# Convolution-GLU feed-forward stage: Strassen weight-sum chain moved from PSUM to SBUF, deeper product buffering in PSUM, shallower staging tiles and reworked load/store slots

A Trainium2 kernel in Tile, reviewed for correctness before it was run.

## The reference

~~~python
import math
import jax, jax.numpy as jnp
from jax import lax
import numpy as np
D_MODEL = 2048
BATCH = 1
SEQ = 512
DEPTH = 1
MIX_WIDTH = D_MODEL
ATTN_WIDTH = MIX_WIDTH // 2
SSM_WIDTH = MIX_WIDTH - ATTN_WIDTH
ATTN_HEAD_DIM = 128
ATTN_HEADS = ATTN_WIDTH // ATTN_HEAD_DIM
MOBA_BLOCK = 256
MOBA_TOPK = 3
Q_CHUNK = 32
SSM_HEAD_DIM = 64
SSM_HEADS = SSM_WIDTH // SSM_HEAD_DIM
SSM_GROUPS = 2
SSM_HEADS_PER_GROUP = SSM_HEADS // SSM_GROUPS
SSM_STATE = 128
SSM_CONV = 4
SSD_CHUNK = 128
XBC_WIDTH = SSM_WIDTH + 2 * SSM_GROUPS * SSM_STATE
IN_COLS = 3 * ATTN_WIDTH + SSM_WIDTH + XBC_WIDTH + SSM_HEADS
SPLIT_POINTS = (ATTN_WIDTH, 2 * ATTN_WIDTH, 3 * ATTN_WIDTH,
                3 * ATTN_WIDTH + SSM_WIDTH, 3 * ATTN_WIDTH + SSM_WIDTH + XBC_WIDTH)
D_FF = 5632
FFN_CONV = 3
EPS = 1e-6
kernel_name = "hymba_moba_ssd_convglu"
def rms_norm(x, w):
    xf = x.astype(jnp.float32)
    y = xf * lax.rsqrt(jnp.mean(xf * xf, axis=-1, keepdims=True) + EPS)
    return (y * w.astype(jnp.float32)).astype(x.dtype)
def causal_dwconv(u, w, bias):
    k_width = w.shape[0]
    s = u.shape[1]
    up = jnp.pad(u, ((0, 0), (k_width - 1, 0), (0, 0)))
    out = bias + up[:, 0:s] * w[0]
    for j in range(1, k_width):
        out = out + up[:, j:j + s] * w[j]
    return out
def moba_attention(q, k, v):
    b, h, s, dh = q.shape
    nb = -(-s // MOBA_BLOCK)
    pad = nb * MOBA_BLOCK - s
    kb = jnp.pad(k, ((0, 0), (0, 0), (0, pad), (0, 0))).reshape(b, h, nb, MOBA_BLOCK, dh)
    vb = jnp.pad(v, ((0, 0), (0, 0), (0, pad), (0, 0))).reshape(b, h, nb, MOBA_BLOCK, dh)
    k_mean = jnp.mean(kb, axis=3)
    n_sel = min(MOBA_TOPK, nb - 1)
    scale = dh ** -0.5
    blk_ids = jnp.arange(nb, dtype=jnp.int32)
    key_off = jnp.arange(MOBA_BLOCK, dtype=jnp.int32)
    gather_blocks = jax.vmap(jax.vmap(lambda blocks, idx: blocks[idx]))
    nq = s // Q_CHUNK
    q_chunks = q.reshape(b, h, nq, Q_CHUNK, dh).transpose(2, 0, 1, 3, 4)
    def chunk_attend(args):
        qc, c = args
        q_pos = c * Q_CHUNK + jnp.arange(Q_CHUNK, dtype=jnp.int32)
        own = (c * Q_CHUNK) // MOBA_BLOCK
        k_own = lax.dynamic_index_in_dim(kb, own, axis=2, keepdims=False)
        v_own = lax.dynamic_index_in_dim(vb, own, axis=2, keepdims=False)
        k_pos = own * MOBA_BLOCK + key_off
        s_own = jnp.einsum('bhqd,bhkd->bhqk', qc, k_own).astype(jnp.float32) * scale
        s_own = jnp.where(k_pos[None, :] <= q_pos[:, None], s_own, -jnp.inf)
        if n_sel == 0:
            p_own = jax.nn.softmax(s_own, axis=-1).astype(v.dtype)
            return jnp.einsum('bhqk,bhkd->bhqd', p_own, v_own)
        gate = jnp.einsum('bhqd,bhnd->bhqn', qc, k_mean).astype(jnp.float32)
        gate = jnp.where(blk_ids < own, gate, -jnp.inf)
        _, sel = lax.top_k(gate, n_sel)
        valid = sel < own
        k_sel = gather_blocks(kb, sel)
        v_sel = gather_blocks(vb, sel)
        s_sel = jnp.einsum('bhqd,bhqjkd->bhqjk', qc, k_sel).astype(jnp.float32) * scale
        s_sel = jnp.where(valid[..., None], s_sel, -jnp.inf).reshape(b, h, Q_CHUNK, n_sel * MOBA_BLOCK)
        p = jax.nn.softmax(jnp.concatenate([s_sel, s_own], axis=-1), axis=-1).astype(v.dtype)
        p_sel = p[..., :n_sel * MOBA_BLOCK].reshape(b, h, Q_CHUNK, n_sel, MOBA_BLOCK)
        p_own = p[..., n_sel * MOBA_BLOCK:]
        return (jnp.einsum('bhqjk,bhqjkd->bhqd', p_sel, v_sel)
                + jnp.einsum('bhqk,bhkd->bhqd', p_own, v_own))
    out = lax.map(chunk_attend, (q_chunks, jnp.arange(nq, dtype=jnp.int32)))
    return out.transpose(1, 2, 0, 3, 4).reshape(b, h, s, dh)
def ssd_chunked_scan(xs, dt, a, bm, cm):
    b, s, g, r, p = xs.shape
    n = bm.shape[-1]
    nc = s // SSD_CHUNK
    L = SSD_CHUNK
    log_a = (dt * a).reshape(b, nc, L, g, r).transpose(0, 3, 4, 1, 2)
    xdt = (xs * dt[..., None]).reshape(b, nc, L, g, r, p)
    bc = bm.reshape(b, nc, L, g, n)
    cc = cm.reshape(b, nc, L, g, n)
    a_cum = jnp.cumsum(log_a, axis=-1)
    tril = jnp.tril(jnp.ones((L, L), dtype=bool))
    seg = a_cum[..., :, None] - a_cum[..., None, :]
    decay = jnp.where(tril, jnp.exp(jnp.where(tril, seg, 0.0)), 0.0)
    cb = jnp.einsum('bclgn,bcsgn->bgcls', cc, bc)
    y_diag = jnp.einsum('bgrcls,bcsgrp->bclgrp', cb[:, :, None] * decay, xdt)
    decay_to_end = jnp.exp(a_cum[..., -1:] - a_cum)
    chunk_states = jnp.einsum('bclgn,bgrcl,bclgrp->cbgrpn', bc, decay_to_end, xdt)
    chunk_decay = jnp.exp(a_cum[..., -1]).transpose(3, 0, 1, 2)
    def carry_state(h, inputs):
        st, dec = inputs
        return h * dec[..., None, None] + st, h
    h0 = jnp.zeros((b, g, r, p, n), xs.dtype)
    _, h_in = lax.scan(carry_state, h0, (chunk_states, chunk_decay))
    y_off = jnp.einsum('bclgn,cbgrpn,bgrcl->bclgrp', cc, h_in, jnp.exp(a_cum))
    return (y_diag + y_off).reshape(b, s, g, r, p)
def hybrid_layer(x, norm1_w, w_in, q_norm_w, k_norm_w, ssm_conv_w, ssm_conv_b, dt_bias, a_log,
                 d_skip, ssm_norm_w, w_out, norm2_w, w_up, ffn_conv_w, ffn_conv_b, w_down):
    b, s, _ = x.shape
    h = rms_norm(x, norm1_w)
    proj = h @ w_in
    q, k, v, z, xbc, dt_raw = jnp.split(proj, SPLIT_POINTS, axis=-1)
    q = rms_norm(q.reshape(b, s, ATTN_HEADS, ATTN_HEAD_DIM), q_norm_w).transpose(0, 2, 1, 3)
    k = rms_norm(k.reshape(b, s, ATTN_HEADS, ATTN_HEAD_DIM), k_norm_w).transpose(0, 2, 1, 3)
    v = v.reshape(b, s, ATTN_HEADS, ATTN_HEAD_DIM).transpose(0, 2, 1, 3)
    attn = moba_attention(q, k, v).transpose(0, 2, 1, 3).reshape(b, s, ATTN_WIDTH)
    xbc = jax.nn.silu(causal_dwconv(xbc, ssm_conv_w, ssm_conv_b))
    xs, bm, cm = jnp.split(xbc, (SSM_WIDTH, SSM_WIDTH + SSM_GROUPS * SSM_STATE), axis=-1)
    xs = xs.astype(jnp.float32).reshape(b, s, SSM_GROUPS, SSM_HEADS_PER_GROUP, SSM_HEAD_DIM)
    bm = bm.astype(jnp.float32).reshape(b, s, SSM_GROUPS, SSM_STATE)
    cm = cm.astype(jnp.float32).reshape(b, s, SSM_GROUPS, SSM_STATE)
    dt = jax.nn.softplus(dt_raw.astype(jnp.float32) + dt_bias.astype(jnp.float32))
    dt = dt.reshape(b, s, SSM_GROUPS, SSM_HEADS_PER_GROUP)
    a = -jnp.exp(a_log.astype(jnp.float32)).reshape(SSM_GROUPS, SSM_HEADS_PER_GROUP)
    y = ssd_chunked_scan(xs, dt, a, bm, cm)
    y = y + d_skip.astype(jnp.float32).reshape(SSM_GROUPS, SSM_HEADS_PER_GROUP)[:, :, None] * xs
    gate = jax.nn.silu(z.astype(jnp.float32)).reshape(b, s, SSM_GROUPS, SSM_HEADS_PER_GROUP * SSM_HEAD_DIM)
    y = y.reshape(b, s, SSM_GROUPS, SSM_HEADS_PER_GROUP * SSM_HEAD_DIM) * gate
    y = rms_norm(y, ssm_norm_w.reshape(SSM_GROUPS, SSM_HEADS_PER_GROUP * SSM_HEAD_DIM))
    ssm = y.reshape(b, s, SSM_WIDTH).astype(x.dtype)
    x = x + jnp.concatenate([attn, ssm], axis=-1) @ w_out
    h = rms_norm(x, norm2_w)
    u = causal_dwconv(h @ w_up, ffn_conv_w, ffn_conv_b)
    u_gate, u_val = jnp.split(u, 2, axis=-1)
    return x + (jax.nn.silu(u_gate) * u_val) @ w_down
def setup_inputs(seed: int = 0) -> dict:
    key = jax.random.key(seed)
    ks = jax.random.split(key, 17)
    def nrm(k, shape, scale):
        return jax.random.normal(k, shape, jnp.float32) * scale
    x = nrm(ks[0], (BATCH, SEQ, D_MODEL), 1.0)
    norm1_w = 1.0 + nrm(ks[1], (DEPTH, D_MODEL), 0.02)
    w_in = nrm(ks[2], (DEPTH, D_MODEL, IN_COLS), D_MODEL ** -0.5)
    q_norm_w = 1.0 + nrm(ks[3], (DEPTH, ATTN_HEAD_DIM), 0.02)
    k_norm_w = 1.0 + nrm(ks[4], (DEPTH, ATTN_HEAD_DIM), 0.02)
    ssm_conv_w = nrm(ks[5], (DEPTH, SSM_CONV, XBC_WIDTH), SSM_CONV ** -0.5)
    ssm_conv_b = nrm(ks[6], (DEPTH, XBC_WIDTH), 0.02)
    dt0 = jnp.exp(jax.random.uniform(ks[7], (DEPTH, SSM_HEADS), jnp.float32,
                                     minval=math.log(1e-3), maxval=math.log(1e-1)))
    dt_bias = dt0 + jnp.log(-jnp.expm1(-dt0))
    a_log = jnp.log(jax.random.uniform(ks[8], (DEPTH, SSM_HEADS), jnp.float32, minval=1.0, maxval=16.0))
    d_skip = 1.0 + nrm(ks[9], (DEPTH, SSM_HEADS), 0.1)
    ssm_norm_w = 1.0 + nrm(ks[10], (DEPTH, SSM_WIDTH), 0.02)
    w_out = nrm(ks[11], (DEPTH, MIX_WIDTH, D_MODEL), MIX_WIDTH ** -0.5)
    norm2_w = 1.0 + nrm(ks[12], (DEPTH, D_MODEL), 0.02)
    w_up = nrm(ks[13], (DEPTH, D_MODEL, 2 * D_FF), D_MODEL ** -0.5)
    ffn_conv_w = nrm(ks[14], (DEPTH, FFN_CONV, 2 * D_FF), FFN_CONV ** -0.5)
    ffn_conv_b = nrm(ks[15], (DEPTH, 2 * D_FF), 0.02)
    w_down = nrm(ks[16], (DEPTH, D_FF, D_MODEL), D_FF ** -0.5)
    return {"x": x, "norm1_w": norm1_w, "w_in": w_in, "q_norm_w": q_norm_w, "k_norm_w": k_norm_w,
            "ssm_conv_w": ssm_conv_w, "ssm_conv_b": ssm_conv_b, "dt_bias": dt_bias, "a_log": a_log,
            "d_skip": d_skip, "ssm_norm_w": ssm_norm_w, "w_out": w_out, "norm2_w": norm2_w,
            "w_up": w_up, "ffn_conv_w": ffn_conv_w, "ffn_conv_b": ffn_conv_b, "w_down": w_down}
def reference(x, norm1_w, w_in, q_norm_w, k_norm_w, ssm_conv_w, ssm_conv_b, dt_bias, a_log,
              d_skip, ssm_norm_w, w_out, norm2_w, w_up, ffn_conv_w, ffn_conv_b, w_down):
    for i in range(DEPTH):
        x = hybrid_layer(x, norm1_w[i], w_in[i], q_norm_w[i], k_norm_w[i], ssm_conv_w[i],
                         ssm_conv_b[i], dt_bias[i], a_log[i], d_skip[i], ssm_norm_w[i], w_out[i],
                         norm2_w[i], w_up[i], ffn_conv_w[i], ffn_conv_b[i], w_down[i])
    return x
_drawn_inputs = setup_inputs
def setup_inputs(seed=0):
    import zlib
    import numpy as np
    out = dict(_drawn_inputs(seed))
    spreads = {}
    factors = {'norm1_w': 2.95,
     'q_norm_w': 8.0,
     'k_norm_w': 8.0,
     'ssm_conv_b': 3.015,
     'ssm_norm_w': 4.67,
     'norm2_w': 4.558,
     'ffn_conv_b': 4.542,
     'd_skip': 24.324}
    for name, (base, spread) in spreads.items():
        noise = np.random.default_rng([zlib.crc32(name.encode()), seed]).standard_normal(out[name].shape)
        drawn = base * np.exp(spread * noise) if base else spread * noise
        out[name] = __import__('jax').numpy.asarray(drawn.astype(out[name].dtype))
    for name, factor in factors.items():
        out[name] = (out[name] * factor).astype(out[name].dtype)
    return out
~~~

## The kernel before

This version passed the check below.

Parts that the change does not touch are left out, as marked.

~~~python
import math
from contextlib import ExitStack
import concourse.bass as bass
import concourse.tile as tile
from concourse import mybir
from concourse._compat import with_exitstack
import concourse._compat as _compat
def _warn_once_fixed(msg, *args, **kwargs):
    kwargs.pop("level", None)
    pass
_compat.warn_once_per_call_stack = _warn_once_fixed
_compat.log.warn_once_per_call_stack = _warn_once_fixed
try:
    import concourse.bass as _b
    _b.log.warn_once_per_call_stack = _warn_once_fixed
except Exception:
    pass
F32 = mybir.dt.float32
F32R = mybir.dt.float32r
BF = mybir.dt.bfloat16
AF = mybir.ActivationFunctionType
OP = mybir.AluOpType
AX = mybir.AxisListType
D = 2048
S = 512
NK = D // 128
DH = 128
NH = 8
FF = 5632
NF = FF // 128
EPS = 1e-6
W_OFF, X_OFF, F_OFF = 20, 36, 4
HALF = 288
NEG = -1e30
# ... lines 35 to 39 left out
NPC = _n
_PC["fcw"], _PC["fcb"], NPF = 0, 264, 352
OT = [x for j in range(8) for x in (j, j + 8)]
PASSES = [(0, 7), (7, 8), (15, 7)]
KT1, KT3, K11, KT2, K21, K22, KT4 = range(7)
PLACE = [4, 5, 0, 6, 2, 3, 7]
KIND = {"P5": KT1, "P7": KT3, "P1": K11, "P6": KT2, "P2": K21, "P3": K22, "P4": KT4}
def plan():
    L = []
    def fm(c0):
        L.extend(("fm", c0, h) for h in range(2))
    XB = 4096
# ... lines 52 to 66 left out
OK_ORDER = list(range(8, 16)) + list(range(8))
def layout(x, norm1_w, w_in, q_norm_w, k_norm_w, ssm_conv_w, ssm_conv_b, dt_bias, a_log,
# ... lines 69 to 72 left out
    W = w_in[0].reshape(NK, 128, -1)
# ... lines 74 to 76 left out
    for kind, a, k in plan():
        if kind == "fm":
            wi.append(pack(W[k * 8:k * 8 + 8, :, a:a + 128]))
        elif kind == "wide":
            wi.append(pack(W[k:k + 2, :, a:a + 512]))
        elif kind == "v":
            wi.append(pack(W[k:k + 4, :, 2048 + a * 256:2048 + a * 256 + 256]))
        else:
            blk = W[k:k + 2]
            if a == 0:
                blk = np.concatenate([blk[:, :, 3072:3072 + 248], blk[:, :, 5632:5648]], axis=2)
            else:
                blk = blk[:, :, 3072 + 248:3072 + 512]
            wz.append(pack(blk))
    wi, wz = c(np.stack(wi)), c(np.stack(wz))
    Wo = w_out[0].reshape(NK, 128, NK, 128)
# ... lines 93 to 96 left out
    wu = c(Wu.transpose(4, 3, 0, 2, 1, 5).reshape(-1, 128, 1024))
    Wd = w_down[0].reshape(NF // 2, 2, 128, NK // 2, 2, 128)
    wds = [Wd[f:f + n].transpose(3, 4, 1, 2, 0, 5).reshape(NK // 2, 4, 128, n * 128) for f, n in PASSES]
    pp = np.zeros((128, NPC), x.dtype)
    pf = np.zeros((128, NPF), x.dtype)
# ... lines 102 to 115 left out
class Paced:
    def __init__(self, eng, key, clk):
        self.eng, self.key, self.clk = eng, key, clk
    def cost(self, name, out, args):
# ... lines 120 to 126 left out
        if self.key == "act":
            return 0.2 + 0.84 * n / 1000
        if self.key == "pool":
            return 0.5 + 0.17 * n
        if name in ("tensor_scalar", "tensor_copy"):
# ... lines 132 to 147 left out
def body(ctx, tc, xT, wi, wz, wo, wu, wd0, wd1, wd2, pp, pf, outT, dbg={}):
    nc = tc.nc
    clk = {"pe": 0.0, "act": 0.0, "dve": 0.0, "pool": 0.0, "last": ("pe", 0.0)}
    V, A_, T, G = (Paced(e, k, clk) for e, k in
                   ((nc.vector, "dve"), (nc.scalar, "act"), (nc.tensor, "pe"), (nc.gpsimd, "pool")))
    consts = ctx.enter_context(tc.tile_pool(name="consts", bufs=1))
    pstack = ExitStack()
    psum = pstack.enter_context(tc.tile_pool(name="psum", bufs=4, space=bass.MemoryType.PSUM))
    dram = ctx.enter_context(tc.tile_pool(name="scratch", bufs=1, space=bass.MemoryType.DRAM))
    ab, cw, work = ExitStack(), ExitStack(), ExitStack()
    wpool = ab.enter_context(tc.tile_pool(name="w", bufs=3))
    abp = ab.enter_context(tc.tile_pool(name="ab", bufs=1))
    cpool = cw.enter_context(tc.tile_pool(name="c", bufs=1, side="right"))
    wk = work.enter_context(tc.tile_pool(name="work", bufs=1, side="right"))
    ctx.enter_context(tc.manual_schedule())
    def acc_tile():
        return psum.tile([128, 512], F32, name="acc", bufs=5)
    def sm_tile():
        return psum.tile([128, 512], F32, name="sm", bufs=3)
    RW = 1024
    BEHIND = 2.5
# ... lines 169 to 171 left out
    def add_chunk(src, width, cuts, uses):
        ci = len(raw_q)
        raw_q.append((src, width))
        o = 0
        for w, u in zip(cuts, uses):
            pieces.append((ci, o, w, u))
            o += w
    raws, his, ready = {}, {}, {}
    def issue_dma(upto):
        while state["dma"] <= min(upto, len(raw_q) - 1):
            ci = state["dma"]
            src, width = raw_q[ci]
            r = wpool.tile([128, RW], F32, name="raw")
# ... lines 185 to 191 left out
    def issue_split(upto):
        while state["split"] <= min(upto, len(pieces) - 1):
# ... lines 194 to 196 left out
            h, l = (wpool.tile([128, 640], F32R, name=n)[:, W_OFF:] for n in ("hi", "lo"))
# ... lines 198 to 211 left out
    A, B = ([abp.tile([128, S + 64], F32R, name="%s%d" % (n, k))[:, X_OFF:X_OFF + S] for k in range(NK)]
            for n in "AB")
    C = [cpool.tile([128, S], F32, name=f"C{k}") for k in range(NK)]
    par = consts.tile([128, NPC], F32, name="par")
    identf = consts.tile([128, 128], F32, name="identf")
    identb = consts.tile([128, 128], BF, name="identb")
    tri = consts.tile([128, 128], F32, name="tri")
    ones = consts.tile([128, 128], F32, name="ones")
    maskb = consts.tile([128, 256], BF, name="maskb")
    rbc = consts.tile([128, S], F32, name="rbc")
    rstd = consts.tile([128, 4], F32, name="rstd")
    epsms = consts.tile([128, 4], F32, name="epsms")
    nhalf = consts.tile([128, 8], F32, name="nhalf")
    ebase = consts.tile([128, 1], F32, name="ebase")
    ea_log = consts.tile([128, 16], F32, name="ea_log")
# ... lines 227 to 229 left out
    def make_consts():
# ... lines 231 to 234 left out
        G.memset(identf, 1.0)
        G.affine_select(tri, tri, pattern=[[1, 128]], base=0, channel_multiplier=-1,
                        compare_op=OP.is_ge, fill=0.0)
        G.affine_select(identf, identf, pattern=[[1, 128]], base=0, channel_multiplier=-1,
                        compare_op=OP.is_equal, fill=0.0)
        V.tensor_copy(identb, identf)
# ... lines 241 to 262 left out
    def tmp():
        return wk.tile([128, 516], F32, name="t", bufs=5)
    u_t = wk.tile([128, 516], F32, name="u")
# ... lines 266 to 269 left out
    def step(e):
        clk["last"] = ("pe", clk["pe"])
        old = clk["pe"], clk["act"], clk["dve"], clk["pool"]
        e[3] = 0
        try:
            say = next(e[0])
        except StopIteration:
            if e in gens:
                gens.remove(e)
            return
        if old != (clk["pe"], clk["act"], clk["dve"], clk["pool"]):
            e[1] = max(clk[k] for k in ("pe", "act", "dve", "pool") if k != "pool" or clk[k] != old[3]) + 0.3
        if e not in gens:
            e[2] = e[2] or say == "soon"
            gens.append(e)
        elif say == "soon":
            e[2] = True
# ... lines 287 to 300 left out
    def ssm_group(g):
        return dict(xs=wk.tile([128, 4, 512], F32, name="xs"),
                    Bf=wk.tile([128, S], F32, name="Bf"), Bt=wk.tile([128, 4, 128], F32, name="Bt"),
                    Cf=wk.tile([128, S], F32, name="Cf"), sz=wk.tile([128, 4, 512], F32, name="sz"))
# ... lines 305 to 326 left out
    dtr = wk.tile([128, 4, 16], F32, name="dtr")
    loga = wk.tile([128, 4, 16], F32, name="loga")
    def g_dt():
# ... lines 330 to 332 left out
        xde = wk.tile([128, 512], F32, name="xde")
# ... lines 334 to 351 left out
    def g_ssm(g, sg):
# ... lines 353 to 355 left out
        acs = wk.tile([128, 4, 8], F32, name="acs")
        ex = wk.tile([128, 3, 4, 8], F32, name="ex")
        la = wk.tile([128, 4, 8], F32, name="la")
# ... lines 359 to 369 left out
        h = wk.tile([128, 512], F32, name="h")
        yield
        pr = sm_tile()
        T.transpose(pr[:32, :128], acs.rearrange("p a b -> p (a b)"), identf)
        row = wk.tile([32, 128], F32, name="row")
        V.tensor_copy(row, pr[:32, :128])
        drow = dram.tile([4, 8, 128], F32, name="drow%d" % g)
        nc.sync.dma_start(drow.rearrange("a b c -> (a b) c"), row)
# ... lines 378 to 386 left out
        for c in range(4):
            cs = slice(c * 128, (c + 1) * 128)
            E = [wk.tile([128, 4, 128], F32, name="E", bufs=2) for _ in range(2)]
# ... lines 390 to 399 left out
            xdt = wk.tile([128, 512], F32, name="xdt")
            xde = wk.tile([128, 512], F32, name="xde")
# ... lines 402 to 412 left out
            y = wk.tile([128, 512], F32, name="y")
# ... lines 414 to 421 left out
            if c < 3:
                ps = sm_tile()
                T.matmul(ps, sg["Bt"][:, c, :], xde, start=True, stop=True)
                if c == 0:
                    A_.activation(h, ps, AF.Copy)
                else:
                    V.tensor_tensor(hv(h), hv(h), bc(ex[:, 2, c, :]), op=OP.mult)
                    V.tensor_tensor(h, h, ps, op=OP.add)
            yield
            V.tensor_tensor(y, y, sg["sz"][:, c, :], op=OP.mult)
            t = tmp()[:, :S]
            ss = wk.tile([128, 1], F32, name="ss", bufs=2)
# ... lines 434 to 446 left out
    def g_q(acc, hd):
        qh = wk.tile([128, S], F32R, name="qh", bufs=2)
        ql = wk.tile([128, S], F32R, name="ql", bufs=2)
# ... lines 450 to 455 left out
        scq = wk.tile([128, 4], F32, name="scq", bufs=3)
# ... lines 457 to 463 left out
    def g_head(acc, hd):
        kt = wk.tile([128, S], F32, name="kt")
# ... lines 466 to 469 left out
        rk = wk.tile([128, 4], F32, name="rk", bufs=2)
# ... lines 471 to 480 left out
        kh = wk.tile([128, S], F32R, name="kh")
        kl = wk.tile([128, S], F32R, name="kl")
# ... lines 483 to 486 left out
        for half in range(2):
# ... lines 488 to 490 left out
            Pt = [wk.tile([128, 512], F32, name="P", bufs=2) for _ in range(nb_)]
            def pv(i):
                return Pt[i][:, :w] if half else Pt[0][:, i * 256:(i + 1) * 256]
            ps = [sm_tile() for _ in range(nb_)]
            def sv(i):
                return ps[i][:, :w] if half else ps[0][:, i * 256:(i + 1) * 256]
            mx = wk.tile([128, 2], F32, name="mx", bufs=2)
            sm = wk.tile([128, 2], F32, name="sum", bufs=2)
            nb = wk.tile([128, 2], F32, name="nb", bufs=2)
# ... lines 500 to 508 left out
            if not half:
                V.reduce_max(mx, ps[0].rearrange("p (a b) -> p a b", a=2), axis=AX.X)
            V.scalar_tensor_tensor(nb, mx, -1.0, hd["scq"][:, 2 * half:2 * half + 2], op0=OP.mult, op1=OP.mult)
            for i in range(2):
# ... lines 513 to 522 left out
            ph = wk.tile([128, 4, 256], F32R, name="PTh")
            pl = wk.tile([128, 4, 256], F32R, name="PTl")
# ... lines 525 to 548 left out
    def mm3(out, ah, al, bh, bl, first, last):
        T.matmul(out, ah, bh, start=first, stop=False)
        T.matmul(out, ah, bl, start=False, stop=False)
        T.matmul(out, al, bh, start=False, stop=last)
    def fm_uses(R, k0, nks, nk_tot, box, done):
        uses = []
        for nk in nks:
            def use(h, l, k0=k0, nk=nk):
                if k0 == 0:
                    box["acc"] = acc_tile()
                for kk in range(nk):
                    k = k0 + kk
                    rh, rl = R(k)
                    mm3(box["acc"], h[:, kk * 128:(kk + 1) * 128], l[:, kk * 128:(kk + 1) * 128], rh, rl,
                        k == 0, k == nk_tot - 1)
                if k0 + nk == nk_tot:
                    done(box["acc"])
            uses.append(use)
            k0 += nk
        return uses
    def wide_use(R, k, box, done, pre=None):
# ... lines 570 to 580 left out
        return use
    def tok_use(k0, nk, cols, box, done):
        pitch = HALF if cols == 264 else cols
        def use(h, l):
            if k0 == 0:
                box["acc"] = [acc_tile() for _ in range(4)]
            edge = k0 == 0 or k0 + nk == NK
            order = [(kk, t) for t in range(4) for kk in range(nk)] if edge else \
                    [(kk, t) for kk in range(nk) for t in range(4)]
            for kk, t in order:
                k = k0 + kk
                ts_ = slice(t * 128, (t + 1) * 128)
                cc = slice(kk * pitch, kk * pitch + cols)
# ... lines 594 to 600 left out
    XR = lambda k: (A[k], B[k])
# ... lines 602 to 610 left out
    def sq_x(k):
        t = ssq_box.pop(k)
        if k == 0:
            ssq_box["s"] = wk.tile([128, S], F32, name="y")
# ... lines 615 to 684 left out
    def add_pair(p):
        pr = {}
        hds = [{"i": 2 * p + i, "pair": pr} for i in range(2)]
        add_fm(lambda acc: spawn(g_q(acc, hds[0])))
        add_fm(lambda acc: spawn(g_head(acc, hds[0])))
        add_fm(lambda acc: spawn(g_q(acc, hds[1])))
        box, vb = {}, {}
        def v_done(t, acc):
            if t == 0:
                vb["v"] = (wk.tile([128, 4, 256], F32R, name="vh"), wk.tile([128, 4, 256], F32R, name="vl"))
# ... lines 695 to 698 left out
            if t == 3:
                pr["v"] = vb["v"]
        for k in range(0, NK, 4):
            add_chunk(next_src("v"), 1024, [512, 512],
# ... lines 703 to 715 left out
    wide(z1_done, lambda k: next_src("wide"), XR, tok=True)
    add_pair(2)
    add_pair(3)
    def split_mix(i):
        k = OK_ORDER[i]
        name = "ssm%d" % ((k - 8) // 4) if k >= 8 else "head%d" % k
        while name not in st:
            advance(True)
        dump("mix%d" % k, C[k])
        A_.activation(A[i], C[k], AF.Copy)
        V.tensor_tensor(B[i], C[k], A[i].bitcast(F32), op=OP.subtract)
    p2 = {}
    def phase2():
        while gens:
            advance(True)
        work.close()
        cw.close()
        p2["cmb"] = ctx.enter_context(tc.tile_pool(name="cmb", bufs=1, side="right"))
        p2["kinds"] = [None] * 7
        for t in (KT1, KT3, K11, KT2, K21):
            p2["kinds"][t] = cmb_tile(t)
        p2["pool"] = work.enter_context(tc.tile_pool(name="work2", bufs=1, side="right"))
        p2["ssq"] = rbc
    def cmb_tile(t):
        pool = p2["cmb"] if t < K22 else p2["cmb2"]
        c = pool.tile([128, 4096 + 64], F32R, name="cmb%d" % t)[:, F_OFF:F_OFF + 4096]
        return c.rearrange("p (a b c) -> p a b c", a=2, b=8)
    x2d = [dram.tile([128, S], F32, name="x2d%d" % j) for j in range(NK)]
    xd = dram.tile([128, 8, 2, 256], F32, name="xd")
    xin = {}
    def load_xin(i):
        xin[i] = p2["pool"].tile([128, S], F32, name="xin", bufs=5)
        nc.sync.dma_start(xin[i], xT[OT[i]])
    def sums(E, g, part=None):
        if part != 1:
            E.tensor_tensor(g[:, 4:6, :], g[:, 1:4:2, :], g[:, 0:2, :], op=OP.subtract)
        if part != 0:
            E.tensor_tensor(g[:, 6, :], g[:, 3, :], g[:, 4, :], op=OP.subtract)
            E.tensor_tensor(g[:, 7, :], g[:, 2, :], g[:, 6, :], op=OP.subtract)
    def square(t, i):
        if i == 0:
            A_.activation(p2["ssq"], t, AF.Square)
        else:
            q = p2["pool"].tile([128, S], F32, name="sq")
            A_.activation(q, t, AF.Square)
            V.tensor_tensor(p2["ssq"], p2["ssq"], q, op=OP.add)
    def g_x2(acc, i):
        if "pool" not in p2:
            phase2()
            for n in range(4):
                load_xin(n)
        j = OT[i]
        t = t_ = xin.pop(i)
        V.tensor_tensor(t, acc, t, op=OP.add)
        if i % 2 == 0:
            p2["g%d" % (i // 2)] = p2["pool"].tile([128, 8, 256], F32, name="gx", bufs=2)
        g = p2["g%d" % (i // 2)]
        yield
        dump("x2_%d" % j, t)
        o = 2 * (i % 2)
        A_.activation(g[:, o:o + 2, :].rearrange("p a b -> p (a b)"), t, AF.Copy, scale=pc("nw2", j))
        nc.sync.dma_start(x2d[j], t)
        if i + 4 < NK:
            load_xin(i + 4)
        if i % 2 == 0:
            square(t, i)
            return
        yield
        for n, ts in enumerate(((KT1, K11), (KT2, K21, KT3))):
            sums(V, g, n)
            for t in ts:
                o = p2["kinds"][t][:, :, i // 2, :]
                A_.activation(o[:, 0], g[:, PLACE[t], :], AF.Copy)
                V.tensor_tensor(o[:, 1], g[:, PLACE[t], :], o[:, 0].bitcast(F32), op=OP.subtract)
        nc.sync.dma_start(xd[:, i // 2], g[:, 3:8:4, :])
        square(t_, i)
    last_acc = []
    MR = lambda k: (A[k], B[k])
    out_start = len(pieces)
    wide(lambda t, acc: spawn(g_x2(acc, t)), lambda k: wo[k // 2], MR)
    for i in range(4, NK):
        box = {}
        for h in range(2):
            add_chunk(wo[8 + (i - 4) * 2 + h], 1024, [512, 512],
                      fm_uses(MR, 8 * h, [4, 4], NK, box, lambda acc, i=i: spawn(g_x2(acc, i)) if i < NK - 1 else last_acc.append(acc)))
    load_x(0)
    nc.sync.dma_start(par, pp)
    issue_dma(0)
    for k in range(1, 4):
        load_x(k)
    make_consts()
    A_.activation(nhalf[:, 7:8], nhalf[:, 7:8], AF.Copy)
    warm = psum.tile([128, 512], F32, name="acc", bufs=5)
    for _ in range(10):
        T.matmul(warm[:, :128], ones, ones, start=True, stop=True)
    V.memset(u_t[:, 0:3], 0.0)
    prep_x(0)
    issue_split(0)
    sq_x(0)
    issue_split(1)
    prep_x(1)
    sq_x(1)
    prep_x(2)
    issue_split(2)
    sq_x(2)
    mix_at = {}
    for j in range(NK):
        mix_at.setdefault(j - (3 if j < 14 else 2), []).append(j)
    for i, (ci, o, w, use) in enumerate(pieces):
        issue_dma(ci + 3)
        clk["pe"] = max(clk["pe"], ready.get(i, 0.0))
        use(*his.pop(i))
        issue_split(i + 3)
        for j in mix_at.get(i - out_start, ()):
            split_mix(j)
        advance()
    while gens:
        advance(True)
    ab.close()
    ve, se, pe, po, sy = nc.vector, nc.scalar, nc.tensor, nc.gpsimd, nc.sync
    lp = ctx.enter_context(tc.tile_pool(name="w2", bufs=1, reuse_waits="tile"))
    p2["par"] = lp.tile([128, NPF], F32, name="par2")
    sy.dma_start(p2["par"], pf)
    def side_tile(pool, shape, name, bufs=1):
        return pool.tile([128] + shape, F32, name=name, bufs=bufs)
    groups = []
    up_kinds = p2["kinds"]
    for i in range(NF):
        groups.append(dict(ph="up", i=i, n=8, kinds=up_kinds,
                           src={"11": wu[4 * i], "12": wu[4 * i + 1], "21": wu[4 * i + 2], "22": wu[4 * i + 3]}))
    for p, (f, n) in enumerate(PASSES):
        kinds = [None] * 7
        for m in range(NK // 2):
            w = (wd0, wd1, wd2)[p][m]
            groups.append(dict(ph="down", p=p, m=m, n=n, kinds=kinds,
                               src={"11": w[0], "12": w[1], "21": w[2], "22": w[3]}))
    items, pos = [], {}
    def put(gi, *names):
        for x in names:
            if 0 <= gi < len(groups):
                pos[gi, x] = len(items)
                items.append((gi, x))
    for gi in range(len(groups) + 1):
        for d, x in ((0, "P5"), (1, "P3"), (0, "P1"), (1, "P4"), (0, "P6"), (0, "P2"), (0, "P7")):
            put(gi - d, x)
    raw, chain, parts = {}, {}, {}
    cols = lambda gi: groups[gi]["n"] * 128
    def load(gi, name):
        if name == "21":
            r = lp.tile([128, 1024], F32, name="rawb", bufs=2)
        else:
            r = lp.tile([128, 1024], F32, name="rawa", bufs=4)
        sy.dma_start(r[:, :cols(gi)], groups[gi]["src"][name[:2]])
        raw[gi, name] = r
    def add(gi, name):
        n = cols(gi)
        if name == "s3":
            r = raw[gi, "21"][:, :n]
            po.tensor_tensor(r, raw[gi, "11"][:, :n], r, op=OP.subtract)
            return
        if name == "s1":
            if gi == 0:
                chain[gi] = lp.tile([128, 1024], F32, name="acc_s", bufs=2)
            else:
                chain[gi] = box["ps"].tile([128, 1024], F32, name="s", bufs=2)
            ve.tensor_tensor(chain[gi][:, :n], raw[gi, "21"][:, :n], raw.pop((gi, "22"))[:, :n], op=OP.add)
            return
        s_ = chain[gi][:, :n]
        if name == "s2":
            ve.tensor_tensor(s_, s_, raw[gi, "11"][:, :n], op=OP.subtract)
        else:
            ve.tensor_tensor(s_, raw[gi, "12"][:, :n], s_, op=OP.subtract)
    SOURCE = {"P1": "11", "P2": "12", "P4": "22b", "P7": "21"}
    def split(k):
        if k >= len(items):
            return
        gi, x = items[k]
        n = cols(gi)
        src = raw[gi, SOURCE[x]] if x in SOURCE else chain[gi]
        h = lp.tile([128, 1024 + 64], F32R, name="hi2", bufs=3)[:, F_OFF:F_OFF + 1024]
        se.activation(h[:, :n], src[:, :n], AF.Copy)
        parts[k] = (h, src)
    def split_lo(k):
        if k >= len(items):
            return
        n = cols(items[k][0])
        h, src = parts[k]
        l = lp.tile([128, 1024 + 64], F32R, name="lo2", bufs=2)[:, F_OFF:F_OFF + 1024]
        ve.tensor_tensor(l[:, :n], src[:, :n], h[:, :n].bitcast(F32), op=OP.subtract)
        parts[k] = (h, l)
    events, after = {}, {}
    def at(slot, fn, *args, where=events):
        where.setdefault(slot, []).append(lambda: fn(*args))
    for gi in range(len(groups)):
        p5, p1 = pos[gi, "P5"], pos[gi, "P1"]
        p6 = pos[gi, "P6"]
        at(p5 - 8, load, gi, "21"), at(p5 - 8, load, gi, "22")
        at(p1 - 7, load, gi, "11"), at(pos[gi, "P2"] - 7, load, gi, "12"), at(pos[gi, "P4"] - 6, load, gi, "22b")
        if gi:
            at(p5 - 3 if gi > 1 else 1, add, gi, "s1", where=after)
            at(p5 - 3 if gi > 1 else 1, add, gi, "s3", where=after)
        else:
            at(-5, add, gi, "s1"), at(0, add, gi, "s3", where=after)
        at(max(p5 - 1, p6 - 4), add, gi, "s2"), at(pos[gi, "P3"] - 3, add, gi, "s4")
    gd = [dram.tile([128, n, 8, 256], F32, name="gd%d" % p) for p, (f, n) in enumerate(PASSES)]
    lds = []
    b_list = []
    def b_load(k):
        if k >= len(b_list):
            return
        p, t, h = b_list[k]
        m = PASSES[p][1] - 4 if h else 4
        if k < 2:
            ld = side_tile(lp, [4, 256], "acc_s", 2)
        else:
            ld = side_tile(box["pool"], [4, 256], "ld", box["depth"])
        sy.dma_start(ld[:, :m, :], gd[p][:, 4 * h:4 * h + m, PLACE[t], :])
        lds.append(ld)
    def b_split(k):
        p, t, h = b_list[k]
        ph = [g for g in groups if g["ph"] == "down" and g["p"] == p][0]["kinds"]
        m = PASSES[p][1] - 4 if h else 4
        if h == 0:
            ph[t] = cmb_tile(t)
        ld = lds.pop(0)
        hi, lo = (ph[t][:, x, 4 * h:4 * h + m, :] for x in range(2))
        se.activation(hi, ld[:, :m, :], AF.Copy)
        (po if h else ve).tensor_tensor(lo, ld[:, :m, :], hi.bitcast(F32), op=OP.subtract)
    def down_pool():
        up_stack.close()
        box["pool"] = ctx.enter_context(tc.tile_pool(name="down", bufs=1, side="right", reuse_waits="tile"))
        box["depth"] = 8
    for p in range(len(PASSES)):
        g0 = NF + 8 * p
        base = pos[g0 - 1, "P5"]
        slots = [1, 2, 3, 4, 5, 6, 7, 8, 9, 10, 10, 11, 12, 13]
        k0 = len(b_list)
        b_list += [(p, t, h) for t in (KT1, K11, KT2, K21, KT3, K22, KT4) for h in range(2)]
        early = 8
        for q in range(14):
            at(base + slots[q], b_split, k0 + q, where=after)
        for q in range(14):
            at(base - 9 + q if q < early else base + slots[q - (8 if p else 6)] + 1, b_load, k0 + q)
        if p == 0:
            at(base + 19, down_pool, where=after)
    x_ld = []
    def x_load(n):
        if n < 4:
            x_ld.append(side_tile(box["pool"], [4, 256], "ld", 6))
            sy.dma_start(x_ld[n], xd[:, 4 * (n % 2):4 * (n % 2) + 4, n // 2, :])
    def x_split(n):
        t, h = (K22, KT4)[n // 2], n % 2
        if h == 0:
            up_kinds[t] = cmb_tile(t)
        o = up_kinds[t][:, :, 4 * h:4 * h + 4, :]
        se.activation(o[:, 0], x_ld[n], AF.Copy)
        ve.tensor_tensor(o[:, 1], x_ld[n], o[:, 0].bitcast(F32), op=OP.subtract)
        x_load(n + 3)
    for n, slot in enumerate((2, 4, 5, 6)):
        at(slot, x_split, n)
    box = {}
    pds = [[dram.tile([128, 2, S], F32, name="pd%d_%d" % (p, m)) for m in range(8)] for p in range(2)]
    def down_after(g, x):
        X, a = g["X"], g["acc"]
        lo, hi = slice(0, 256), slice(256, 512)
        src, row, half, op = {"P1": (X[:, lo], 0, lo, OP.add), "P6": (X[:, lo], 0, hi, OP.add),
                              "P7": (X[:, lo], 1, hi, OP.add), "P4": (X[:, lo], 1, lo, OP.add),
                              "P5": (X[:, hi], 1, hi, OP.add), "P3": (X[:, hi], 0, hi, OP.add),
                              "P2": (g.get("Y"), 0, lo, OP.add)}[x]
        if x == "P2":
            src = src[:, lo]
        ve.tensor_tensor(a[:, row, half], src, a[:, row, half], op=op)
        if g is groups[-1]:
            done = {"P7": (1, hi), "P3": (0, slice(0, S)), "P4": (1, lo)}.get(x)
            if done:
                sy.dma_start(outT[2 * g["m"] + done[0]][:, done[1]], a[:, done[0], done[1]])
        elif x == "P4":
            m, p = g["m"], g["p"]
            dst = pds[p][m] if p < 2 else outT[2 * m:2 * m + 2].rearrange("t p s -> p t s")
            at(pos[groups.index(g), "P4"] + 1, sy.dma_start, dst, a)
    def up_after(g, x):
        X, i = g["X"], g["i"]
        ug, uv = box["ug%d" % (i % 2)], box["uv%d" % (i % 2)]
        if x in ("P1", "P6", "P5"):
            g[x] = side_tile(box["pool"], [256], "c" + x, 2 if x == "P5" else 1)
            se.activation(g[x], X[:, 256:] if x == "P5" else X[:, :256], AF.Copy)
        elif x == "P2":
            ve.tensor_tensor(ug[:, 2:258], g["Y"][:, :256], g["P1"], op=OP.add)
        elif x == "P7":
            ve.tensor_tensor(uv[:, 258:514], X[:, :256], g["P5"], op=OP.add)
        elif x == "P3":
            ve.tensor_tensor(ug[:, 258:514], X[:, 256:], g["P6"], op=OP.add)
        else:
            ve.tensor_tensor(uv[:, 2:258], X[:, :256], rbc[:, :256], op=OP.mult)
            up_side(i, ug, uv)
    def up_side(i, ug, uv):
        pool = box["pool"]
        tt = {}
        def conv(u, ci, name, n):
            if n == 0:
                tt[name] = side_tile(pool, [S], name)
                se.activation(tt[name], u[:, 2:514], AF.Identity, bias=pc("fcb", ci), scale=pc("fcw", ci * 3 + 2))
            ve.scalar_tensor_tensor(tt[name], u[:, n:n + S], pc("fcw", ci * 3 + n), tt[name],
                                    op0=OP.mult, op1=OP.add)
        def val0():
            conv(uv, NF + i, "tv", 0)
            se.activation(tt["tg"], tt["tg"], AF.Silu)
        def last():
            if i % 2 == 0:
                box["gt"] = side_tile(pool, [8, 256], "gt")
            o = 2 * (i % 2)
            po.tensor_tensor(box["gt"][:, o:o + 2, :].rearrange("p a b -> p (a b)"), tt["tg"], tt["tv"], op=OP.mult)
        def t_sums(n):
            sums(po, box["gt"], n)
            if n:
                pr = i // 2
                p = max(q for q in range(3) if PASSES[q][0] <= pr)
                at(t0 + (11 if i < NF - 1 else 9), sy.dma_start, gd[p][:, pr - PASSES[p][0]], box["gt"])
        t0 = pos[i, "P4"]
        for d, fn in ((0, lambda: ve.tensor_tensor(ug[:, 2:514], ug[:, 2:514], rbc, op=OP.mult)),
                      (1, lambda: ve.tensor_tensor(uv[:, 258:514], uv[:, 258:514], rbc[:, 256:], op=OP.mult)),
                      (3, lambda: conv(ug, i, "tg", 0)), (4, lambda: conv(ug, i, "tg", 1)), (5, val0),
                      (6, lambda: conv(uv, NF + i, "tv", 1)), (6, last)):
            at(t0 + d, fn, where=after)
        if i % 2:
            at(t0 + 7, t_sums, 0, where=after), at(t0 + (10 if i < NF - 1 else 8), t_sums, 1, where=after)
    def down_acc(gi):
        g = groups[gi]
        m, p = g["m"], g["p"]
        if gi < NF + 2:
            a = g["acc"] = side_tile(lp, [2, S], "acc_s", 2)
        else:
            a = g["acc"] = side_tile(box["pool"], [2, S], "acc", 4)
        if p == 0:
            for j in range(2):
                sy.dma_start(a[:, j, :], x2d[2 * m + j])
        else:
            sy.dma_start(a, pds[p - 1][m])
    for gi, g in enumerate(groups):
        if g["ph"] == "down":
            p5 = pos[gi, "P5"]
            at(p5 - 2 if gi == NF else p5 - 5 if gi == NF + 1 else p5 - 2 if gi == NF + 2 else p5 - 6, down_acc, gi,
               where=after)
    up_stack = ExitStack()
    def start_up():
        work.close()
        p2["cmb2"] = ctx.enter_context(tc.tile_pool(name="cmb2", bufs=1, side="right", reuse_waits="tile"))
        box["pool"] = up_stack.enter_context(tc.tile_pool(name="up", bufs=1, side="right", reuse_waits="tile"))
        box["depth"] = 6
        for n in ("ug0", "uv0", "ug1", "uv1"):
            box[n] = box["pool"].tile([128, 516], F32, name=n)
            ve.memset(box[n][:, 0:2], 0.0)
        x_load(0), x_load(1), x_load(2)
    at(2, lambda: stat_mm(p2["ssq"], box["ps"].tile([128, 512], F32, name="y")))
    at(3, lambda: G.tensor_tensor(rstd, rstd, nhalf[:, 0:4], op=OP.pow))
    at(4, lambda: stat_bc(box["ps"].tile([128, 512], F32, name="y")))
    def run(slot, where=events):
        for fn in where.pop(slot, ()):
            fn()
    def step_slot(slot):
        run(slot)
        if slot > -2:
            split_lo(slot + 2)
        run(slot, after)
        split(slot + 3)
    for slot in range(min(events), -3):
        run(slot)
    step_slot(-3)
    split_lo(0)
    spawn(g_x2(last_acc[0], NK - 1))
    while gens:
        advance(True)
    pstack.close()
    box["ps"] = ctx.enter_context(tc.tile_pool(name="psum2", bufs=2, space=bass.MemoryType.PSUM,
                                               reuse_waits="tile"))
    step_slot(-2), step_slot(-1)
    for k, (gi, x) in enumerate(items):
        g = groups[gi]
        if x == "P5":
            g["X"] = box["ps"].tile([128, 512], F32, name="x")
        if x == "P2":
            g["Y"] = box["ps"].tile([128, 512], F32, name="y")
        out = g["Y"][:, :256] if x == "P2" else g["X"][:, 256:] if x in ("P5", "P3") else g["X"][:, :256]
        h, l = parts.pop(k)
        bk = g["kinds"][KIND[x]]
        n = g["n"]
        fresh = x in ("P5", "P2")
        for part in ((range(n - 1), range(n - 1, n)) if k < 2 else (range(n),)):
            for q in part:
                w = h[:, q * 128:(q + 1) * 128]
                pe.matmul(out, w, bk[:, 0, q, :], start=fresh and q == 0, stop=False, skip_group_check=True)
                pe.matmul(out, w, bk[:, 1, q, :], start=False, stop=False, skip_group_check=True)
            for q in part:
                pe.matmul(out, l[:, q * 128:(q + 1) * 128], bk[:, 0, q, :], start=False, stop=q == n - 1,
                          skip_group_check=True)
        if k == 0:
            start_up()
        (up_after if g["ph"] == "up" else down_after)(g, x)
        step_slot(k)
    for slot in sorted(events):
        run(slot)
_DRAM = ["xT", "wi", "wz", "wo", "wu", "wd0", "wd1", "wd2", "pp", "pf"]
def kernel(**inputs):
    import numpy as _np
    import concourse.bacc as _bacc
    import concourse.tile as _tile
    from concourse.bass_utils import run_bass_kernel_spmd as _run
    nc = _bacc.Bacc("TRN2", target_bir_lowering=False, num_devices=1, dynamic_dma_scratch_size=1024)
    arrays = layout(**{k: _np.asarray(v) for k, v in inputs.items()})
    args = [nc.dram_tensor(n, arrays[n].shape, mybir.dt.from_np(arrays[n].dtype), kind="ExternalInput").ap()
            for n in _DRAM]
    args.append(nc.dram_tensor("outT", (NK, 128, S), F32, kind="ExternalOutput").ap())
    with _tile.TileContext(nc) as tc:
        body(tc, *args)
    r = _run(nc, [arrays], core_ids=[0])
    y = r.results[0]["outT"].reshape(D, S)
    return _np.ascontiguousarray(y.T)[None]
~~~

## The change

The running weight sum that feeds products P5, P6 and P3 becomes an SBUF tile `s` with two buffers for every group, so the special case for group 0 goes away. The four PSUM banks this frees give the product tiles `x` and `y` four buffers each. The 8 KiB per partition that `s` costs is paid for by cutting the `ld` staging depth from 6 to 4 in the up phase and from 8 to 6 in the down phase, with the early loads shortened to match. The store of the last gated pair is issued a few slots later, so the sync queue is less likely to wait on GpSimd.

~~~diff
--- before.py
+++ after.py
@@ -873,12 +873,9 @@
             r = raw[gi, "21"][:, :n]
             po.tensor_tensor(r, raw[gi, "11"][:, :n], r, op=OP.subtract)
             return
         if name == "s1":
-            if gi == 0:
-                chain[gi] = lp.tile([128, 1024], F32, name="acc_s", bufs=2)
-            else:
-                chain[gi] = box["ps"].tile([128, 1024], F32, name="s", bufs=2)
+            chain[gi] = lp.tile([128, 1024], F32, name="s", bufs=2)
             ve.tensor_tensor(chain[gi][:, :n], raw[gi, "21"][:, :n], raw.pop((gi, "22"))[:, :n], op=OP.add)
             return
         s_ = chain[gi][:, :n]
         if name == "s2":
@@ -943,26 +940,26 @@
         (po if h else ve).tensor_tensor(lo, ld[:, :m, :], hi.bitcast(F32), op=OP.subtract)
     def down_pool():
         up_stack.close()
         box["pool"] = ctx.enter_context(tc.tile_pool(name="down", bufs=1, side="right", reuse_waits="tile"))
-        box["depth"] = 8
+        box["depth"] = 6
     for p in range(len(PASSES)):
         g0 = NF + 8 * p
         base = pos[g0 - 1, "P5"]
         slots = [1, 2, 3, 4, 5, 6, 7, 8, 9, 10, 10, 11, 12, 13]
         k0 = len(b_list)
         b_list += [(p, t, h) for t in (KT1, K11, KT2, K21, KT3, K22, KT4) for h in range(2)]
-        early = 8
+        early = 6
         for q in range(14):
             at(base + slots[q], b_split, k0 + q, where=after)
         for q in range(14):
-            at(base - 9 + q if q < early else base + slots[q - (8 if p else 6)] + 1, b_load, k0 + q)
+            at(base - 9 + q if q < early else base + slots[q - (6 if p else 4)] + 1, b_load, k0 + q)
         if p == 0:
             at(base + 19, down_pool, where=after)
     x_ld = []
     def x_load(n):
         if n < 4:
-            x_ld.append(side_tile(box["pool"], [4, 256], "ld", 6))
+            x_ld.append(side_tile(box["pool"], [4, 256], "ld", 4))
             sy.dma_start(x_ld[n], xd[:, 4 * (n % 2):4 * (n % 2) + 4, n // 2, :])
     def x_split(n):
         t, h = (K22, KT4)[n // 2], n % 2
         if h == 0:
@@ -1029,9 +1026,9 @@
             sums(po, box["gt"], n)
             if n:
                 pr = i // 2
                 p = max(q for q in range(3) if PASSES[q][0] <= pr)
-                at(t0 + (11 if i < NF - 1 else 9), sy.dma_start, gd[p][:, pr - PASSES[p][0]], box["gt"])
+                at(t0 + (11 if i < NF - 1 else 13), sy.dma_start, gd[p][:, pr - PASSES[p][0]], box["gt"])
         t0 = pos[i, "P4"]
         for d, fn in ((0, lambda: ve.tensor_tensor(ug[:, 2:514], ug[:, 2:514], rbc, op=OP.mult)),
                       (1, lambda: ve.tensor_tensor(uv[:, 258:514], uv[:, 258:514], rbc[:, 256:], op=OP.mult)),
                       (3, lambda: conv(ug, i, "tg", 0)), (4, lambda: conv(ug, i, "tg", 1)), (5, val0),
@@ -1060,9 +1057,9 @@
     def start_up():
         work.close()
         p2["cmb2"] = ctx.enter_context(tc.tile_pool(name="cmb2", bufs=1, side="right", reuse_waits="tile"))
         box["pool"] = up_stack.enter_context(tc.tile_pool(name="up", bufs=1, side="right", reuse_waits="tile"))
-        box["depth"] = 6
+        box["depth"] = 4
         for n in ("ug0", "uv0", "ug1", "uv1"):
             box[n] = box["pool"].tile([128, 516], F32, name=n)
             ve.memset(box[n][:, 0:2], 0.0)
         x_load(0), x_load(1), x_load(2)
@@ -1085,9 +1082,9 @@
     spawn(g_x2(last_acc[0], NK - 1))
     while gens:
         advance(True)
     pstack.close()
-    box["ps"] = ctx.enter_context(tc.tile_pool(name="psum2", bufs=2, space=bass.MemoryType.PSUM,
+    box["ps"] = ctx.enter_context(tc.tile_pool(name="psum2", bufs=4, space=bass.MemoryType.PSUM,
                                                reuse_waits="tile"))
     step_slot(-2), step_slot(-1)
     for k, (gi, x) in enumerate(items):
         g = groups[gi]
~~~

## The check

The check is the build for the chip, then a run in the instruction-level simulator with its race detector on. The run must end, and the outputs must be finite and agree with the reference within bounds. The ways it can end:

A. it passes
B. a data race: two accesses to the same memory (SBUF, PSUM or DRAM) that nothing orders, a PSUM bank conflict among them
C. a semaphore race: a wait that different increments can meet, or an increment or clear that is not ordered with a wait and can change what the wait sees
D. deadlock or hang: instructions wait on each other for ever, whether the build finds the cycle, the simulator stops, or the run times out
E. NaN or inf turns up in an output or on the way
F. wrong values: finite, but they differ from the reference by more than the check allows
G. a read of memory that was never written or still holds another tile's data, or an access out of bounds
H. the build refuses the kernel: no space, an operand or instruction that the hardware rules do not allow, or a check of the builder such as low-precision accumulation
I. the chip stops the program with an error

## The review, before the run

**PSUM.** `x` and `y` are each `[128, 512]` F32, one bank. Four of each fill 8 banks, and `pstack.close()` precedes the new pool. X(gi) lives from P5 to P4, ten slots, and groups start seven apart, so two are live at once. `stat_mm` and `stat_bc` take extra `y` tiles; four buffers cover them. P5 and P2 still issue the `start` that clears a bank's written-bits, so P1 overwrites and later products accumulate, as before. Safe.

**Chain tile `s`.** DVE writes it (s1, s2, s4); ACT reads it in `split` and DVE in `split_lo`. For gi=0, s1 is at slot -5, s2 at -1 and s4 at 3; the last read is `split_lo(6)` at slot 4. gi=1 takes the second buffer at slot 1. gi=2 needs the first again at slot 9. Safe.

**`acc_s`.** Now used only by `b_load` 0 and 1, then `down_acc` for NF and NF+1. With base = `pos[NF-1,"P5"]`, the splits are at base+1 and base+2 and the accumulators load at base+5 and base+9. Two slots suffice.

**SBUF space.** `lp` gains 2×4096 bytes, `up` loses 2×4096 and `down` loses 2×4096. The peaks equal those of the passing version.

**`ld` depth, up phase.** `x_load` makes four tiles, and its literal 4 matches `box["depth"]`. In pass 0, q=0,1 use `acc_s` and q=2..5 fill the four slots. q=6 loads at base+4, after split 2 at base+3. q=13 loads at base+11, after split 9 at base+10, and is split at base+13.

**`ld` depth, down phase.** Six early loads fill six slots. q=6 loads at its pass's base+2, after split 0 at base+1. q=13 loads at base+9, after split 7 at base+8. Loads and `lds.pop(0)` keep the same order.

**Least trusted place.** The last `gt` store moves from `t0 + 9` to `t0 + 13`. For i=NF-1, t0 is base+10, so the store is issued at base+23. `down_pool` still runs at base+19 and calls `up_stack.close()`, so the store reads a tile of a closed pool. The old 9 fitted exactly, since events run before `after` in a slot.

What the bytes do:
- `up` is laid out by first use: ug/uv 8256 bytes, `ld` 16384, c-tiles 4096, tg/tv 4096, then `gt` at about 32832–41024.
- `down` places `acc` at 0–16384 and `ld` at 16384–40960, so `gt` underlies only `ld` slots 4 and 5.
- From base+19 to base+23 only `acc` slots 0 and 1 are written (NF+2 at base+19, NF+3 at base+22).
- The first `down` `ld` load is at base+47 and slot 4 is written at base+51, well after the store.

`down` is opened with `reuse_waits="tile"`, which appears to make each new tile wait only for the tiles it overlaps. If a release counts all accessors, traced order is a valid serial order and the data are right. If closing the pool forbids later use, the build refuses it. If the whole pool must drain first, the NF+2 accumulator load on the sync queue waits for a store queued behind it. No visible line settles this.

On the DRAM side, `gd[2]` is first read at about base+103, so the later store is in time.

**Numerics.** Operations and their order are unchanged; the sums stay F32.

The byte layout and traced order favour a pass, with real weight left on the closed-pool read.

A 0.42, B 0.09, C 0.01, D 0.18, E 0.01, F 0.02, G 0.12, H 0.14, I 0.01

Forecast: A

## The result

The version deadlocked.

~~~text
DeadlockException: Deadlock detected!
  line 1125, in kernel: with _tile.TileContext(nc) as tc:
~~~

## The repair

A later version passed the same check. Against the failing version:

~~~diff
--- before.py
+++ after.py
@@ -1021,27 +1021,27 @@
             if i % 2 == 0:
                 box["gt"] = side_tile(pool, [8, 256], "gt")
             o = 2 * (i % 2)
             po.tensor_tensor(box["gt"][:, o:o + 2, :].rearrange("p a b -> p (a b)"), tt["tg"], tt["tv"], op=OP.mult)
         def t_sums(n):
             sums(po, box["gt"], n)
             if n:
                 pr = i // 2
                 p = max(q for q in range(3) if PASSES[q][0] <= pr)
-                at(t0 + (11 if i < NF - 1 else 13), sy.dma_start, gd[p][:, pr - PASSES[p][0]], box["gt"])
+                at(t0 + (11 if i < NF - 1 else 9), sy.dma_start, gd[p][:, pr - PASSES[p][0]], box["gt"])
         t0 = pos[i, "P4"]
         for d, fn in ((0, lambda: ve.tensor_tensor(ug[:, 2:514], ug[:, 2:514], rbc, op=OP.mult)),
                       (1, lambda: ve.tensor_tensor(uv[:, 258:514], uv[:, 258:514], rbc[:, 256:], op=OP.mult)),
                       (3, lambda: conv(ug, i, "tg", 0)), (4, lambda: conv(ug, i, "tg", 1)), (5, val0),
                       (6, lambda: conv(uv, NF + i, "tv", 1)), (6, last)):
             at(t0 + d, fn, where=after)
         if i % 2:
-            at(t0 + 7, t_sums, 0, where=after), at(t0 + (10 if i < NF - 1 else 8), t_sums, 1, where=after)
+            at(t0 + 7, t_sums, 0, where=after), at(t0 + (10 if i < NF - 1 else 7), t_sums, 1, where=after)
     def down_acc(gi):
         g = groups[gi]
         m, p = g["m"], g["p"]
         if gi < NF + 2:
             a = g["acc"] = side_tile(lp, [2, S], "acc_s", 2)
         else:
             a = g["acc"] = side_tile(box["pool"], [2, S], "acc", 4)
         if p == 0:
             for j in range(2):
~~~

## Which parts matter

Each of these was run through the same check:

- only the part of the repair at lines 1030 to 1030 (from `at(t0 + (11 if i < NF - 1 else 13), sy.dma_start, gd[p][:, pr - PASSES`) of the failing version: passed the check
- only the part of the repair at lines 1038 to 1038 (from `at(t0 + 7, t_sums, 0, where=after), at(t0 + (10 if i < NF - 1 else 8),`) of the failing version: deadlocked, as before

## Why

The fault is one number, the slot of the last gated pair's store: `at(t0 + (11 if i < NF - 1 else 13), sy.dma_start, gd[p][:, pr - PASSES[p][0]], box["gt"])`.

Count slots from base = `pos[NF-1,"P5"]`. Groups start seven items apart, and `pos[NF-1,"P4"]` is base+10, so for i = NF-1 t0 is base+10. The old offset 9 put the store at base+19. The new offset 13 puts it at base+23.

In code order, the relevant steps are:

1. At base+18, `t_sums` 1 does the last GpSimd write of `gt`.
2. At base+19, in the `after` list, `down_pool` runs `up_stack.close()` and opens pool `down` in the space of pool `up`.
3. Later in that same list, `down_acc` for NF+2 runs (its P5 is base+21, minus 2). It takes the first `acc` tile from `down` and loads it with `sy.dma_start`.
4. At base+22, `down_acc` for NF+3 does the same (P5 at base+28, minus 6).
5. At base+23, the store reads `gt`, a tile of the closed pool, again through `sy`.

The waiter is an `acc` load at step 3 or 4. The holder is `gt`, released only after its last accessor, the store at step 5. The load stands ahead of the store in the sync queue, so the store cannot be reached until the load has gone, and the load waits for the store. The build reports this when the Tile context closes: `DeadlockException: Deadlock detected!` at `with _tile.TileContext(nc) as tc:`.

No other path shows in the printed code. The store's only dependents are what reuses `up`'s space and the reads of `gd[2]`, which start about base+103. The only tiles taken from `down` before base+23 are those two `acc` tiles. Every other access to `up` is traced before `down_pool`.

In the passing version the store was also at base+19, but in `events`. `step_slot` calls `run(slot)` before `run(slot, after)`, so the store was traced before the pool closed and before any `acc` load.

The repair at line 1030 puts 9 back. Alone it passed the check, so it removes the fault. It is a cure: the store once more precedes the loads that need the space, so the wait points backwards in the queue. The repair at line 1038 moves the last `t_sums` from `t0 + 8` to `t0 + 7`. Alone it deadlocked as before. It only finishes the GpSimd sums a slot earlier and has nothing to do with the cycle.

The rest of the change stayed in the version that passed with line 1030 alone. That covers the chain tile in SBUF, `bufs=4` in `psum2`, the `ld` depths 4 and 6 and the new `early`, so none of these deadlocks without the late store. Whether the late store would deadlock without them was not run.

The evidence does not settle which of the two `acc` loads is stuck. Nor does it settle why `acc` waits for `gt`: their bytes may overlap, or `down` may wait for more of `up` than its own bytes. The message names no instruction or tile.

## On a chip

The build stops, so no program reaches the chip. If the wait were emitted, the core would hang: the Trainium skill's "DMA: Bandwidth & Descriptors" says a DMA's semaphore wait is done by the issuing sequencer before dispatch, so the sync queue would never reach the store behind it. Whether the bytes of `acc` and `gt` really clash, so that dropping the wait would damage data, nothing shown says.

## The review in hindsight

The review found the place and the mechanism: it put the store at base+23 and the pool change at base+19, and wrote "the NF+2 accumulator load on the sync queue waits for a store queued behind it". It gave D 0.18 and chose A.

The step that went wrong is "which appears to make each new tile wait only for the tiles it overlaps", joined to a byte layout "by first use". No printed line settles either. The reassurance "If a release counts all accessors, traced order is a valid serial order" also fails. A release that counts a store traced later makes an earlier load that needs the release wait for a later instruction, and both are on `sy`.

The code gave a stronger sign than the layout. The review noted that "The old 9 fitted exactly", with `run(slot)` ahead of `run(slot, after)`. That placed the last use of `up` just before its close, and the new offset broke that order. Having written "No visible line settles this", the review still leaned on the layout.

## What to carry to other kernels

When a change moves a store or any last use to a later slot, find where its pool is closed and compare the two in traced order. If a load into the successor pool goes on the same queue ahead of that last use, the load can wait for an instruction behind it, and the build can then report a deadlock. An argument from assumed byte offsets does not clear this; keep every access to the old pool ahead of its close. Here moving the store back was enough to pass the check, while only finishing its producer earlier still deadlocked.
